# A change to a kernel

A Trainium2 kernel in raw Bass for eight cores. Each change is traced through the code before it is run; then its result is given, and at the end why.

## The inputs

From the reference program:

~~~python
D_MODEL = 1024
BATCH = 2
SEQ = 8192
DEPTH = 1
MIX_WIDTH = D_MODEL
ATTN_WIDTH = MIX_WIDTH // 2
SSM_WIDTH = MIX_WIDTH - ATTN_WIDTH
HEAD_DIM = 64
N_Q_HEADS = ATTN_WIDTH // HEAD_DIM
N_KV_HEADS = 2
KV_GROUP = N_Q_HEADS // N_KV_HEADS
WINDOW = 128
BLOCK = 128
ROPE_THETA = 500000.0
ROT_DIM = HEAD_DIM // 4
SSM_GROUP_CH = 16
N_SSM_GROUPS = SSM_WIDTH // SSM_GROUP_CH
SSM_STATE = 64
DT_MIN = 0.001
DT_MAX = 0.1
D_FF = 128 * ((8 * D_MODEL // 3 + 127) // 128)
CONV_WIDTH = 3
NORM_EPS = 1e-5
Q_COLS = N_Q_HEADS * HEAD_DIM
KV_COLS = N_KV_HEADS * HEAD_DIM
IN_COLS = Q_COLS + 2 * KV_COLS + SSM_WIDTH
MASK_VALUE = -1e30
def setup_inputs(seed: int = 0) -> dict:
    key = jax.random.key(seed)
    ks = jax.random.split(key, 28)
    f32 = jnp.float32
    nrm = lambda k, shape, s: jax.random.normal(k, shape, f32) * s
    gain = lambda k, shape: 1.0 + 0.01 * jax.random.normal(k, shape, f32)
    L_, G, P, C = DEPTH, N_SSM_GROUPS, SSM_STATE, SSM_GROUP_CH
    x = jax.random.normal(ks[0], (BATCH, SEQ, D_MODEL), f32)
    lam_im = math.pi * jnp.broadcast_to(jnp.arange(P, dtype=f32), (L_, G, P)) + 0.01 * jax.random.normal(ks[6], (L_, G, P), f32)
    log_step = jax.random.uniform(ks[7], (L_, G), f32, math.log(DT_MIN), math.log(DT_MAX))
    return {
        "x": x,
        "ln1_g": gain(ks[1], (L_, D_MODEL)),
        "w_in": nrm(ks[2], (L_, D_MODEL, IN_COLS), D_MODEL ** -0.5),
        "b_in": nrm(ks[3], (L_, IN_COLS), 0.02),
        "sinks": nrm(ks[4], (L_, N_Q_HEADS), 1.0),
        "lam_re": -0.5 + 0.01 * jax.random.normal(ks[5], (L_, G, P), f32),
        "lam_im": lam_im,
        "log_step": log_step,
        "ssm_b_re": nrm(ks[8], (L_, G, P, C), (2 * C) ** -0.5),
        "ssm_b_im": nrm(ks[9], (L_, G, P, C), (2 * C) ** -0.5),
        "ssm_c_re": nrm(ks[10], (L_, G, C, P), (2 * P) ** -0.5),
        "ssm_c_im": nrm(ks[11], (L_, G, C, P), (2 * P) ** -0.5),
        "ssm_d": nrm(ks[12], (L_, G, C), 1.0),
        "w_glu": nrm(ks[13], (L_, SSM_WIDTH, SSM_WIDTH), SSM_WIDTH ** -0.5),
        "b_glu": nrm(ks[14], (L_, SSM_WIDTH), 0.02),
        "g_attn": gain(ks[15], (L_, ATTN_WIDTH)),
        "g_ssm": gain(ks[16], (L_, SSM_WIDTH)),
        "w_out": nrm(ks[17], (L_, MIX_WIDTH, D_MODEL), MIX_WIDTH ** -0.5),
        "ln2_g": gain(ks[18], (L_, D_MODEL)),
        "w_up": nrm(ks[19], (L_, D_MODEL, 2 * D_FF), D_MODEL ** -0.5),
        "conv_w": nrm(ks[20], (L_, CONV_WIDTH, 2 * D_FF), CONV_WIDTH ** -0.5),
        "conv_b": nrm(ks[21], (L_, 2 * D_FF), 0.02),
        "w_down": nrm(ks[22], (L_, D_FF, D_MODEL), D_FF ** -0.5),
        "lnf_g": gain(ks[23], (D_MODEL,)),
    }
~~~

## The kernel

This version passes the check below. Parts that the changes do not touch are left out, as marked.

~~~python
import math
from contextlib import ExitStack
import numpy as np
import ml_dtypes
import concourse.bass as bass
import concourse.mybir as mybir
from concourse.bass_utils import run_bass_kernel_spmd
F32 = mybir.dt.float32
I32 = mybir.dt.int32
BF = mybir.dt.bfloat16
AF = mybir.ActivationFunctionType
ALU = mybir.AluOpType
AX = mybir.AxisListType
D = 1024
SEQ = 8192
QT = 2048
NH = 8
G = 32
DFF = 2816
NFC = DFF // 128
# ... lines 21 to 23 left out
NTOK = QT + 128
# ... lines 25 to 30 left out
    def up(self, name, event, by=1):
        self.n[name] = self.n.get(name, 0) + by
        self.value[name, event] = self.n[name]
        return by
    def of(self, name, event):
        return 1 if self.known is None else self.known.value[name, event]
    def last(self, name):
        return 1 if self.known is None else self.known.n[name]
SEMS = """consts memo w_in0 w_in1 w_in2 w_in3 w_in4 w_in5 w_vec w_pool x_in0 x_in1 x_in2 sq std rstd hn hn_tp hnT u_acc u_out z_zero
z_tp z_act z_vec acc rope_in0 rope_in1 rope_a rope_b rope_add v_out v_tiles
# ... lines 41 to 50 stand in the diff
PH_P = "ssm_in prep_v prep_a mul_a mul_b comb bx_tp lb kt kt_out t_zero t_put".split()
PH_C = ("ang sin absv cos decay_arg decay coef bu_pre pre swap state st_copy bu rot_v sum_pool scan rot y_acc y_out gelu "
# ... lines 53 to 59 stand in the diff
def build_program(known):
    nc = bass.Bass("TRN2", target_bir_lowering=False)
    cnt = Counts(known)
    def din(name, shape, dt=F32):
        return nc.dram_tensor(name, list(shape), dt, kind="ExternalInput").ap()
    xw = din("xw", [NT, 128, D])
    xo_d = din("xo", [QT, D])
    xh_d = din("xh", [8, D])
    win = din("win", [15, 128, 8 * 128])
    ball_d = din("ball", [128, 11])
    bub_d = din("bub", [128, 512])
    g1_d = din("g1", [128, 8])
    ropec_d = din("ropec", [128, 2304])
    ropes_d = din("ropes", [128, 2304])
    mask_d = din("mask", [128, 512])
    sink_d = din("sinkb", [128, 8])
    flags_d = din("flags", [128, 4])
    identb_d = din("identb", [128, 128], BF)
    swapj_d = din("swapj", [128, 128])
    ones_d = din("onesm", [128, 128])
    lre_d = din("lre", [128, G])
    lim_d = din("lim", [128, G])
    lstep_d = din("lstep", [128, G])
    sgn_d = din("sgn", [128, 1])
    bs1_d = din("bs1", [128, G * 16])
    bs2_d = din("bs2", [128, G * 16])
    cs1_d = din("cs1", [128, G * 16])
    cs2_d = din("cs2", [128, G * 16])
    dsk_d = din("dsk", [128, G])
    jcol_d = din("jcol", [128, NJ])
    wglu_d = din("wglu", [512, 512])
# ... lines 91 to 97 stand in the diff
    wdown_d = din("wdown", [DFF, D])
    lnf_d = din("lnf", [128, D])
    out_d = nc.dram_tensor("out", [QT, D], F32, kind="ExternalOutput").ap()
    hs_d = nc.dram_tensor("hs", [QT, D], F32, kind="Internal").ap()
    gs_d = nc.dram_tensor("gs", [512, 8, NJ], F32, kind="Internal").ap()
    es = ExitStack()
    psum = es.enter_context(nc.psum_tensor("psum", [128, 8, 512], F32))
    ps = [psum[:, i, :] for i in range(8)]
    psb = [p.bitcast(BF) for p in ps]
    psumb = psum[:].rearrange("p a b -> p (a b)").bitcast(BF)
    sem = {s: es.enter_context(nc.semaphore(s)) for s in SEMS}
    def at(name, event):
        return sem[name], cnt.of(name, event)
    def end(name):
        return sem[name], cnt.last(name)
    def up(name, event, by=1):
        return sem[name], cnt.up(name, event, by)
    base = (nc.sbuf_base + 31) // 32 * 32
    top = [0]
    def f32(name, n):
        t = nc.alloc_sbuf_tensor_at(name, [128, n], F32, offset=base + 4 * top[0])
        top[0] += (n + 7) // 8 * 8
        return t[:]
    def bf(name, n):
        t = nc.alloc_sbuf_tensor_at(name, [128, n], BF, offset=base + 4 * top[0])
        top[0] += (n // 2 + 7) // 8 * 8
        return t[:]
    ident_b = bf("ident_b", 128)
# ... lines 126 to 129 left out
    sinkb = f32("sink_s", 8)
    ball = f32("ball_s", 11)
    bub = f32("bub_s", 512)
    g1 = f32("g1_s", 8)
    sgn = f32("sgn_s", 1)
    dsk = f32("dsk_s", G)
# ... lines 136 to 148 stand in the diff
    zf = zflat.bitcast(F32)
    yv = zf.rearrange("p (g t) -> p g t", g=G)
    yq = zf.rearrange("p (c w) -> p c w", c=4)
    ybq = zflat.rearrange("p (c w) -> p c w", c=4)
    YBO = 2 * 8 * NJ
    R_Q = top[0]
    qTt = bf("qT", 4 * 17 * 128).rearrange("p (c t) -> p c t", c=4)
    kTt = bf("kT", 18 * 128)
    Vt = bf("V", 18 * 128).rearrange("p (j n) -> p j n", j=18)
    R_A = top[0]
    winb = bf("winb", 8 * 1920).rearrange("p (c n) -> p c n", c=8)
    hnT = [bf(f"hnT{i}", 8 * 1024).rearrange("p (c t b) -> p c t b", c=8, t=8) for i in range(2)]
    xt = [f32(f"xt{i}", 1024) for i in range(3)]
    hnb = [bf(f"hnb{i}", 1024) for i in range(3)]
    ub = [bf(f"ub{i}", 8 * 512).rearrange("p (g t c) -> p g t c", g=G, t=8) for i in range(2)]
    vT = bf("vT", 1024).rearrange("p (n t b) -> p n t b", t=8, b=16)
# ... lines 165 to 169 left out
    top[0] = R_Q
    wst = [f32(f"wst{i}", 1024) for i in range(6)]
    top[0] = R_A
    mixT = bf("mixT", 8 * QT).rearrange("p (c t) -> p c t", c=8)
    mixH = bf("mixH", 64).rearrange("p (c t) -> p c t", c=8)
    R_B = top[0]
# ... lines 176 to 184 left out
    top[0] = R_Q
# ... lines 186 to 189 left out
    top[0] = R_B
# ... lines 191 to 206 left out
    top[0] = R_XB
    Cd = bf("Cd", 4096).rearrange("p (g n) -> p g n", g=G)
    top[0] = R_P
# ... lines 210 to 213 left out
    assert top[0] <= R_XB
    R_M = R_A + 4 * QT // 2
    top[0] = R_M
    bs1, bs2, cs1, cs2 = (f32(nm, 512).rearrange("p (g c) -> p g c", g=G) for nm in ["bs1_s", "bs2_s", "cs1_s", "cs2_s"])
    Kt = bf("Kt", G * 128).rearrange("p (g n) -> p g n", g=G)
    assert top[0] <= R_B - 32
    SSM_IN = [(pr["lre"], lre_d), (pr["lim"], lim_d), (pr["dt"], lstep_d)] + [
        (t.rearrange("p g c -> p (g c)"), d) for t, d in [(bs1, bs1_d), (bs2, bs2_d), (cs1, cs1_d), (cs2, cs2_d)]]
    top[0] = R_M
    D1 = f32("D1", 8 * 256).rearrange("p (g j) -> p g j", g=8)
    D2 = f32("D2", 8 * 256).rearrange("p (g j) -> p g j", g=8)
    top[0] = R_P
# ... lines 226 to 229 left out
    wv = f32("wv", 2 * NJ).rearrange("p (g j) -> p g j", g=2)
    P1 = [bf(f"P1{i}", 2 * NJ).rearrange("p (g j) -> p g j", g=2) for i in range(2)]
    P2 = [bf(f"P2{i}", 2 * NJ).rearrange("p (g j) -> p g j", g=2) for i in range(2)]
    AB = f32("AB", 16)
    st = f32("st", 8)
    assert top[0] <= 53215, top[0]
# ... lines 236 to 241 stand in the diff
    hn2H = bf("hn2H", 64).rearrange("p (c t) -> p c t", c=8)
    R_H = top[0]
    top[0] = R_B
    gsg = f32("gsg", 8 * 4 * NJ).rearrange("p (t c n) -> p t c n", t=8, c=4)
    grs = f32("grs", 8 * NJ).rearrange("p (t n) -> p t n", t=8)
    gx2 = [f32(f"gx2{i}", 4 * NJ).rearrange("p (c n) -> p c n", c=4) for i in range(2)]
    wstD = f32("wstD", 8 * 256).rearrange("p (c n) -> p c n", c=8)
    xt2 = [f32(f"xr{i}", 1024) for i in range(2)]
    ht2 = [f32(f"ht{i}", 1024) for i in range(2)]
    hb2 = [bf(f"hb{i}", 1024) for i in range(2)]
    st2 = [f32(f"st2{i}", 2) for i in range(2)]
    assert top[0] <= 53215, top[0]
    top[0] = R_Z
# ... lines 255 to 282 stand in the diff
    wout_v = wout_d.rearrange("(c p) n -> p c n", p=128)
    wd_v = wdown_d.rearrange("(f p) n -> p f n", p=128)
    def bc16(t):
        return t.unsqueeze(2).to_broadcast([128, G, 16])
    WCH = [(ch, i % 6) for i, ch in enumerate((6, 7, 8, 9, 4, 14, 0, 10, 1, 11, 2, 12, 3, 13, 5))]
# ... lines 288 to 293 left out
    def jobs_in_slot(i):
        w, t = divmod(i, 8)
# ... lines 296 to 303 left out
    def rope_cols(w, h, cj):
        if cj == 5:
            lo, nn, nt = (4 * h, 8, 4) if w > 5 else (0, 2, 8)
# ... lines 307 to 330 left out
    def pe(e):
# ... lines 332 to 339 left out
        def project_u(t):
            if t == 0:
                for ch in (6, 8):
                    e.wait_ge(*at("w_vec", ch))
                    e.wait_ge(*at("w_pool", ch + 1))
# ... lines 345 to 360 left out
        def project(w, kind, h, n):
            hn = hnT[w % 2]
            if kind == "r":
                cols, num = rope_cols(w, h, n)[0:2]
                for i, (s, ch) in enumerate((("rope_a", n), ("rope_b", 10 + n))):
# ... lines 366 to 370 left out
                    ins.then_inc(*up("acc", b))
            elif kind == "v":
# ... lines 373 to 377 left out
                ins.then_inc(*up("acc", b))
            else:
# ... lines 380 to 384 left out
                ins.then_inc(*up("acc", b))
# ... lines 386 to 398 left out
        def scores(n):
            for h in range(8):
                b0 = 64 * (h // 4)
# ... lines 402 to 473 left out
        for k in range(4):
# ... lines 475 to 484 left out
            e.matmul(ps[0][:, 0:8], swapj, AB[:, 8:16], start=True, stop=True).then_inc(*up("swap", k))
# ... lines 486 to 493 left out
        e.wait_ge(*end("w_glu"))
        def glu(t):
            for m in range(4):
                k = t * 4 + m
                if k >= 6:
                    e.wait_ge(*at("gate", k - 6))
# ... lines 500 to 502 left out
                ins.then_inc(*up("glu", k))
        glu(0)
        for t in range(8):
            if t + 1 < 8:
                glu(t + 1)
            e.wait_ge(*at("gsq", t))
            if t >= 2:
                e.wait_ge(*at("gms", t - 2))
            for kc in range(4):
                ins = e.matmul(ps[6 + t % 2][:, 0:NJ], onesm, gx2[t % 2][:, kc, :], start=(kc == 0), stop=(kc == 3))
            ins.then_inc(*up("gss", t))
        e.wait_ge(*end("w_out"))
        e.wait_ge(*end("mix_s"))
        e.wait_ge(*end("mix_h"))
        def oproj(n):
            for hf in range(2):
                if n > 0:
                    e.wait_ge(*at("res", (n - 1, hf)))
                for f in range(8):
                    if n == 0:
                        ins = e.matmul(ps[4 + hf][0:8, :], mixH[:, f, :], woutb[:, f, hf * 512:(hf + 1) * 512], start=(f == 0), stop=(f == 7))
                    else:
                        ins = e.matmul(ps[4 + hf], mixT[:, f, (n - 1) * 128:n * 128], woutb[:, f, hf * 512:(hf + 1) * 512], start=(f == 0), stop=(f == 7))
                ins.then_inc(*up("proj", (n, hf)))
        oproj(0)
        for n in range(17):
            if n + 1 < 17:
                oproj(n + 1)
            r = 8 if n == 0 else 128
            e.wait_ge(*at("res_hn", n))
            if n >= 2:
                e.wait_ge(*at("hn2T", n - 2))
            for c in range(8):
                ins = e.transpose(psb[6 + n % 2][:, c * r:(c + 1) * r], hb2[n % 2][0:r, c * 128:(c + 1) * 128], ident_b[0:r, 0:r])
# ... lines 537 to 572 stand in the diff
                for f in range(NFC):
                    ins = e.matmul(ps[(n % 2) * 2 + hf], actT[:, f, n * 128:(n + 1) * 128], wdb[:, f, hf * 512:(hf + 1) * 512], start=(f == 0), stop=(f == NFC - 1))
                ins.then_inc(*up("down", (n, hf)))
    def act(e):
        e.wait_ge(*end("consts"))
        e.wait_ge(*end("memo"))
        def square(t):
# ... lines 580 to 583 left out
            e.activation(hnb[s], xt[s], AF.Square, scale=1.0 / 32, accum_out=sst[s][:, 0:1]).then_inc(*up("sq", t))
            e.wait_ge(*at("sq", t))
            e.activation(sst[s][:, 1:2], sst[s][:, 0:1], AF.Sqrt, bias=epst).then_inc(*up("std", t))
        def turned(t):
            w = t // 8
            e.wait_ge(*at("hn_tp", t))
            if t >= 16:
                e.wait_ge(*at("u_acc", t - 16))
                if t % 8 == 0 and w - 2 in last_job:
                    e.wait_ge(*at("acc", last_job[w - 2]))
            e.activation(hnT[w % 2][:, :, t % 8, :], psb[6 + t % 2].rearrange("p (c t) -> p c t", c=8), AF.Copy).then_inc(*up("hnT", t))
        square(0)
        for i in range(NT + 1):
# ... lines 597 to 600 left out
            for w, c in z_slot(i):
                k = 4 * w + c
                if k % 2 == 0:
                    e.wait_ge(*at("z_tp", k))
                    e.activation(Z[:, c * 8:(c + 1) * 8, 1 + 128 * w:129 + 128 * w], psb[2].rearrange("p (g b) -> p g b", g=8),
                                 AF.Copy).then_inc(*up("z_act", k))
        for s in PH_A:
            e.wait_ge(*end(s))
        def expo(n):
# ... lines 610 to 612 left out
            for h in range(8):
                e.activation(pbf[n % 2][:, h, :], ssb[:, h, :], AF.Exp, bias=negm[:, h:h + 1],
                             accum_out=rsum[:, h:h + 1]).then_inc(*up("expo", (n, h)))
# ... lines 616 to 618 left out
        for n in range(17):
# ... lines 620 to 624 left out
            e.activation(ptb[:, 0:8, :], psb[4].rearrange("p (j q) -> p j q", j=8), AF.Copy).then_inc(*up("pt0", n))
            e.wait_ge(*at("att_sq", n))
            e.activation(arstd, ass, AF.Sqrt, bias=epst).then_inc(*up("att_std", n))
            e.wait_ge(*at("att_tp", n))
            src = psb[7][:, 0:512].rearrange("p (c t b) -> p c t b", c=4, b=16)
            if n == 0:
                e.activation(mixH[:, 0:4, :], src[:, :, :, 15], AF.Copy).then_inc(*up("att_mix", n))
# ... lines 632 to 643 left out
        e.activation(pr["R"], pr["a"], AF.Exp, scale=2048.0).then_inc(*up("prep_a", "R"))
        for nm, x, ab, s_, c_ in (("p", an9, ki9, pw[0][1], pw[0][0]), ("w", pr["th2"], pr["ab"], pr["fB"], pr["fA"])):
# ... lines 646 to 648 left out
            e.activation(c_, ab, AF.Sin, bias=halfpi, scale=-1.0).then_inc(*up("prep_a", ("cos", nm)))
        for i, dst in enumerate((LBx, LB[2], LB[1], LB[0])):
            for hf in range(2):
                k = 2 * i + hf
                e.wait_ge(*at("bx_tp", k))
                e.activation(dst[:, hf * 16:(hf + 1) * 16, :], psumb[:, hf * 2048:(hf + 1) * 2048].rearrange("p (g n) -> p g n", g=16),
                             AF.Copy).then_inc(*up("lb", k))
        for g4 in range(8):
            e.wait_ge(*at("kt", g4))
            e.activation(Kt[0:16, g4 * 4:(g4 + 1) * 4, :], ps[4 + g4 % 4][0:16, :].rearrange("p (g n) -> p g n", g=4),
                         AF.Copy).then_inc(*up("kt_out", g4))
        for s in PH_P:
            e.wait_ge(*end(s))
        def tables(k):
# ... lines 663 to 670 left out
            e.activation(C1[i], C1[i], AF.Sin, bias=halfpi, scale=-1.0).then_inc(*up("cos", k))
# ... lines 672 to 681 left out
        def gate(t):
            for m in range(4):
                k = t * 4 + m
                e.wait_ge(*at("glu", k))
                e.activation(gsg[:, t, m, :], ps[k % 6][:, 0:NJ], AF.Sigmoid, bias=bglu[:, m:m + 1]).then_inc(*up("gate", k))
        gate(0)
        for t in range(8):
            if t + 1 < 8:
                gate(t + 1)
            e.wait_ge(*at("gated", t))
            if t >= 2:
                e.wait_ge(*at("gss", t - 2))
            e.activation(gx2[t % 2], gsg[:, t, :, :], AF.Square, scale=512.0 ** -0.5).then_inc(*up("gsq", t))
        e.wait_ge(*at("gms", 7))
# ... lines 696 to 701 stand in the diff
        for n in range(17):
            if n + 1 < 17:
                root2(n + 1)
            e.wait_ge(*at("res_tp", n))
            if n == 0:
                e.activation(hn2H, psb[6][:, 0:64].rearrange("p (c t) -> p c t", c=8), AF.Copy).then_inc(*up("hn2T", n))
            else:
                e.activation(hn2T[:, :, (n - 1) * 128:n * 128], psb[6 + n % 2].rearrange("p (c t) -> p c t", c=8),
# ... lines 710 to 749 stand in the diff
        e.wait_ge(*end("consts"))
        def weight(ch, s):
            e.wait_ge(*at(f"w_in{s}", ch))
            e.tensor_tensor(winb[:, :, ch * 128:(ch + 1) * 128], wst[s].rearrange("p (c n) -> p c n", c=8),
                            g1.unsqueeze(2).to_broadcast([128, 8, 128]), ALU.mult).then_inc(*up("w_vec", ch))
        def norm(t):
# ... lines 756 to 760 left out
        def u_out(t):
# ... lines 762 to 765 left out
            e.scalar_tensor_tensor(ub[w % 2][:, :, t % 8, :], bub.rearrange("p (g c) -> p g c", g=G), flags[:, w // 2:w // 2 + 1],
                                   ps[t % 2].rearrange("p (g c) -> p g c", g=G), ALU.mult, ALU.add).then_inc(*up("u_out", t))
        def rope(w, h, cj):
# ... lines 769 to 780 left out
            for s, ps_b, dst, bias, tab in (("rope_a", b, tA, ball[:, cj:cj + 1], c_), ("rope_b", b + 1, tB, ball[:, 5 + cj:6 + cj], s_)):
                e.wait_ge(*at("acc", ps_b))
# ... lines 783 to 785 left out
                e.scalar_tensor_tensor(o, x, bias, tab, ALU.add, ALU.mult).then_inc(*up(s, (w, h, cj)))
        for ch in (6, 8):
            weight(ch, {6: 0, 8: 2}[ch])
        norm(0)
        for i in range(NT + 1):
# ... lines 791 to 800 left out
            for w, kind, h, n in jobs_in_slot(i):
                if kind == "r":
                    rope(w, h, n)
                elif kind == "v":
                    b = acc_at["v_out", (w, h)]
                    e.wait_ge(*at("acc", b))
# ... lines 807 to 809 left out
                    e.tensor_scalar(dst.rearrange("p n t b -> p t n b"), ps[4 + b % 2][:, 0:num].rearrange("p (t n b) -> p t n b", t=nt, b=16),
                                    ball[:, 10:11], None, ALU.add).then_inc(*up("v_out", (w, h)))
                else:
                    b = acc_at["v_tiles", (w, h)]
                    e.wait_ge(*at("acc", b))
# ... lines 815 to 818 left out
        def softmax(n):
            mk = maskt[:, 0:256] if n == 1 else maskt[:, 256:512]
            for k in range(4):
# ... lines 822 to 824 left out
                e.scalar_tensor_tensor(ssb[:, 2 * k:2 * k + 2, :], ps[k].rearrange("p (h k) -> p h k", h=2), 0.125,
                                       mk.unsqueeze(1).to_broadcast([128, 2, 256]), ALU.mult, ALU.add).then_inc(*up("masked", (n, k)))
# ... lines 827 to 833 left out
            e.tensor_tensor(esk, sinkb, negm, ALU.add).then_inc(*up("esk", n))
            e.wait_ge(*at("esk_exp", n))
            e.tensor_tensor(den, rsum, esk, ALU.add).then_inc(*up("den", n))
# ... lines 837 to 839 left out
        for n in range(17):
# ... lines 841 to 853 left out
            e.scalar_tensor_tensor(attb, att, 1.0 / 512, att, ALU.mult, ALU.mult, accum_out=ass).then_inc(*up("att_sq", n))
# ... lines 855 to 863 left out
        def step(ins, event=None):
# ... lines 865 to 928 left out
        for i in range(14):
# ... lines 930 to 935 left out
            if i < 8:
                if i >= 2:
                    e.wait_ge(*at("bx_tp", i - 2))
                e.tensor_tensor(xb[i % 2], x1, second(i), ALU.add if i in (2, 3) else ALU.subtract).then_inc(*up("comb", i))
# ... lines 940 to 949 left out
        def angles(k):
# ... lines 951 to 960 left out
            e.scalar_tensor_tensor(x, ki.bitcast(I32), -TWO_PI, x, ALU.mult, ALU.add).then_inc(*up("ang", (k, 2)))
            e.wait_ge(*at("ang", (k, 2)))
            e.tensor_scalar(x, x, PI, -PI, ALU.min, ALU.max).then_inc(*up("ang", (k, 3)))
        def earlier(k):
# ... lines 965 to 970 left out
            for gi in range(8):
                e.wait_ge(*at("bu_pre", (k, gi // 2)))
                F = ps[gi // 2][:, gi % 2 * 256:gi % 2 * 256 + 256]
                for i, dd in enumerate((D1, D2)):
# ... lines 975 to 977 left out
                    e.scalar_tensor_tensor(junk, F, 1.0, dd[:, gi, ::-1], ALU.mult, ALU.mult,
                                           accum_out=AB[:, 8 * i + gi:8 * i + gi + 1]).then_inc(*up("pre", (k, gi, i)))
            e.wait_ge(*at("swap", k))
            e.scalar_tensor_tensor(st, ps[0][:, 0:8], sgn[:, 0:1], AB[:, 0:8], ALU.mult, ALU.add).then_inc(*up("state", k))
            e.wait_ge(*at("state", k))
        def rotate(q):
# ... lines 984 to 986 left out
            e.tensor_tensor(tm1[q % 2], ps[q % 2].rearrange("p (g j) -> p g j", g=2), C1[i][:, 2 * j:2 * j + 2, 1:NJ], ALU.mult).then_inc(*up("rot_v", (q, 0)))
# ... lines 988 to 990 left out
            e.tensor_tensor(tm2, ps[2 + q % 2].rearrange("p (g j) -> p g j", g=2), S1[i][:, 2 * j:2 * j + 2, 1:NJ], ALU.mult).then_inc(*up("rot_v", (q, 1)))
        def scan(q):
# ... lines 993 to 998 left out
            for n in range(2):
                g = 2 * q + n
                e.tensor_tensor_scan(wv[:, n, 1:NJ], p["rho8"][:, g:g + 1].to_broadcast([128, 256]), tm1[q % 2][:, n, :], st[:, 2 * j + n:2 * j + n + 1],
                                     ALU.mult, ALU.add).then_inc(*up("scan", (q, n)))
# ... lines 1003 to 1008 left out
        def y_out(q):
            for j in range(2):
                g = 2 * q + j
                e.wait_ge(*at("y_acc", (q, j)))
                e.scalar_tensor_tensor(yv[:, g, 0:NJ], Z[:, g, 768:1025], dsk[:, g:g + 1], ps[4 + (q % 2) * 2 + j][:, 0:NJ],
                                       ALU.mult, ALU.add).then_inc(*up("y_out", (q, j)))
# ... lines 1015 to 1030 left out
        def mean(t):
            e.wait_ge(*at("gss", t))
            e.tensor_copy(grs[:, t, :], ps[6 + t % 2][:, 0:NJ]).then_inc(*up("gms", t))
        for t in range(8):
            e.wait_ge(*at("gate", 4 * t + 3))
            e.tensor_tensor(gsg[:, t, :, :], gsg[:, t, :, :], yq[:, :, t * NJ:(t + 1) * NJ], ALU.mult).then_inc(*up("gated", t))
# ... lines 1037 to 1039 left out
        e.wait_ge(*at("gstd", "all"))
        for t in range(8):
            e.reciprocal(grs[:, t, :], grs[:, t, :]).then_inc(*up("grs", t))
# ... lines 1043 to 1045 left out
        e.tensor_tensor(mixH[:, 4:8, :], gsg[:, :, :, 0].rearrange("p t c -> p c t"),
                        grs[:, :, 0].unsqueeze(1).to_broadcast([128, 4, 8]), ALU.mult).then_inc(*up("mix_h", "all"))
        def resid(n):
            s = n % 2
            r = 8 if n == 0 else 128
            e.wait_ge(*at(f"xr_in{s}", n))
            if n >= 2:
                e.wait_ge(*at(f"hs_out{s}", n - 2) if n > 2 else at("res_hn", 0))
                e.wait_ge(*at("res_tp", n - 2))
            for hf in range(2):
# ... lines 1056 to 1093 stand in the diff
        for n in range(16):
            s = n % 2
            e.wait_ge(*at(f"hr_in{s}", n))
            if n >= 2:
                e.wait_ge(*at(f"out_w{s}", n - 2))
            for hf in range(2):
# ... lines 1100 to 1108 stand in the diff
            e.scalar_tensor_tensor(ob[s], ob[s], st3[s][:, 1:2], lnf, ALU.mult, ALU.mult).then_inc(*up("fin_out", n))
    def normed(e, t):
        e.wait_ge(*at("grs", t))
        e.tensor_tensor(mixT.rearrange("p c (j t) -> p c j t", t=8)[:, 4:8, :, t], gsg[:, t, :, 1:NJ],
                        grs[:, t, 1:NJ].unsqueeze(1).to_broadcast([128, 4, 256]), ALU.mult).then_inc(*up("mix_s", t))
    def pool(e):
        e.wait_ge(*end("consts"))
        for ch, s in WCH:
            if ch in (6, 8):
                continue
            e.wait_ge(*at(f"w_in{s}", ch))
            e.tensor_tensor(winb[:, :, ch * 128:(ch + 1) * 128], wst[s].rearrange("p (c n) -> p c n", c=8),
                            g1.unsqueeze(2).to_broadcast([128, 8, 128]), ALU.mult).then_inc(*up("w_pool", ch))
        e.memset(Z[:, :, 0:1], 0.0).then_inc(*up("z_zero", "all"))
        for i in range(NT + 1):
            for w, kind, h, n in jobs_in_slot(i):
                if kind != "r":
                    continue
# ... lines 1127 to 1130 left out
                e.tensor_tensor(dst.rearrange("p n t b -> p t n b"), a, b, ALU.add).then_inc(*up("rope_add", (w, h, n)))
# ... lines 1132 to 1135 left out
        e.memset(TT, 0.0).then_inc(*up("t_zero", "all"))
# ... lines 1137 to 1146 left out
        for k in range(4):
            for q in range(4 * k, 4 * k + 4):
                e.wait_ge(*at("rot_v", (q, 1)))
                e.tensor_tensor(tm1[q % 2], tm1[q % 2], tm2, ALU.add).then_inc(*up("sum_pool", q))
            if k > 0:
                widen(e, k - 1)
        widen(e, 3)
        for s in PH_C:
            e.wait_ge(*end(s))
        for hf in range(2):
            e.wait_ge(*at("wg_in", ("g", hf)))
            e.tensor_copy(wglub[:, :, hf * 256:(hf + 1) * 256], wstD[:, 0:4, :]).then_inc(*up("w_glu", hf))
# ... lines 1159 to 1169 stand in the diff
                      yq[:, k, 0:8 * NJ].rearrange("p (t n) -> p t n", t=8)).then_inc(*up("y_bf", k))
    def v4(t):
        return t.rearrange("p (g t c) -> p g t c", g=16, t=8)
    def factors(i, second):
        gs = slice(i % 2 * 16, i % 2 * 16 + 16)
        k = i // 2
# ... lines 1176 to 1181 left out
    def sp(e):
        for dst, src in CONSTS[0:4]:
            e.dma_start(out=dst, in_=src).then_inc(*up("consts", "all", 16))
# ... lines 1185 to 1189 left out
        def wload(i):
            ch, s = WCH[i]
# ... lines 1192 to 1194 left out
            e.dma_start(out=wst[s], in_=win[ch]).then_inc(*up(f"w_in{s}", ch, 16))
# ... lines 1196 to 1199 left out
        for dst, src in CONSTS[4:]:
            e.dma_start(out=dst, in_=src).then_inc(*up("consts", "all", 16))
# ... lines 1202 to 1213 left out
        for dst, src in SSM_IN:
            e.dma_start(out=dst, in_=src).then_inc(*up("ssm_in", "all", 16))
        e.wait_ge(*end("kt_out"))
        e.wait_ge(*end("t_zero"))
        for s in range(8):
            e.dma_start(out=TT[s * 16:(s + 1) * 16, :, s * 16:128], in_=Kt[0:16, :, 0:128 - s * 16]).then_inc(*up("t_put", "all", 16))
# ... lines 1220 to 1225 left out
                e.dma_start(out=dst[t], in_=yv[t * 16:(t + 1) * 16, 8 * k:8 * k + 8, 0:NJ]).then_inc(*up("g_out", k, 16))
            e.wait_ge(*at("g_out", k))
            e.dma_start(out=yq[:, k, 0:8 * NJ], in_=gs_d[128 * k:128 * k + 128].rearrange("c t n -> c (t n)")).then_inc(*up("y_in", k, 16))
        for s in PH_C:
            e.wait_ge(*end(s))
        for hf in range(2):
# ... lines 1232 to 1237 stand in the diff
        def rload(n):
            if n >= 2:
                e.wait_ge(*at("res", (n - 2, 1)))
            if n == 0:
                e.dma_start(out=xt2[0][0:8], in_=xh_d).then_inc(*up("xr_in0", n, 16))
            else:
                e.dma_start(out=xt2[n % 2], in_=xo_d[(n - 1) * 128:n * 128, :]).then_inc(*up(f"xr_in{n % 2}", n, 16))
        for n in range(17):
            rload(n)
            if n > 0:
                e.wait_ge(*at("res", (n, 1)))
                e.dma_start(out=hs_d[(n - 1) * 128:n * 128, :], in_=ht2[n % 2]).then_inc(*up(f"hs_out{n % 2}", n, 16))
        for s in PH_D:
            e.wait_ge(*end(s))
        for fc in range(NFC):
# ... lines 1253 to 1265 stand in the diff
            e.dma_start(out=hr[n % 2], in_=hs_d[n * 128:(n + 1) * 128, :]).then_inc(*up(f"hr_in{n % 2}", n, 16))
            if n >= 1:
                e.wait_ge(*at("fin_out", n - 1))
                e.dma_start(out=out_d[(n - 1) * 128:n * 128, :], in_=ob[(n - 1) % 2]).then_inc(*up(f"out_w{(n - 1) % 2}", n - 1, 16))
        e.wait_ge(*at("fin_out", 15))
        e.dma_start(out=out_d[15 * 128:16 * 128, :], in_=ob[1]).then_inc(*up("out_w1", 15, 16))
        e.wait_ge(*end("out_w0"))
        e.wait_ge(*end("out_w1"))
# ... lines 1274 to 1290 left out
def _host_inputs(inp):
# ... lines 1292 to 1295 left out
    def pcol(v):
        return np.ascontiguousarray(np.asarray(v, f32).reshape(-1, 128).T)
# ... lines 1298 to 1316 left out
    shared = dict(
# ... lines 1318 to 1322 left out
    sinks = np.asarray(inp["sinks"], f32)[0]
    shared["sinkb"] = np.ascontiguousarray(np.broadcast_to(sinks[None, :], (128, 8))).astype(f32)
    lre = np.asarray(inp["lam_re"], f32)[0].T
    lim = np.asarray(inp["lam_im"], f32)[0].T
    shared["lre"] = np.ascontiguousarray(np.concatenate([lre, lre], 0))
    shared["lim"] = np.ascontiguousarray(np.concatenate([lim, lim], 0))
    shared["lstep"] = np.ascontiguousarray(np.broadcast_to(np.asarray(inp["log_step"], f32)[0][None, :], (128, G))).astype(f32)
    shared["sgn"] = np.concatenate([-np.ones((64, 1), f32), np.ones((64, 1), f32)], 0)
    bre = np.asarray(inp["ssm_b_re"], f32)[0].transpose(1, 0, 2).reshape(64, G * 16)
    bim = np.asarray(inp["ssm_b_im"], f32)[0].transpose(1, 0, 2).reshape(64, G * 16)
    shared["bs1"] = np.ascontiguousarray(np.concatenate([bre, bim], 0))
    shared["bs2"] = np.ascontiguousarray(np.concatenate([bim, bre], 0))
    cre = np.asarray(inp["ssm_c_re"], f32)[0].transpose(2, 0, 1).reshape(64, G * 16)
    cim = np.asarray(inp["ssm_c_im"], f32)[0].transpose(2, 0, 1).reshape(64, G * 16)
    shared["cs1"] = np.ascontiguousarray(np.concatenate([cre, cim], 0))
    shared["cs2"] = np.ascontiguousarray(np.concatenate([cim, cre], 0))
    dsk = np.asarray(inp["ssm_d"], f32)[0].T
    shared["dsk"] = np.ascontiguousarray(np.tile(dsk, (8, 1)))
    shared["jcol"] = np.ascontiguousarray(np.broadcast_to(np.arange(257, dtype=f32)[None, :], (128, 257)))
    shared["wglu"] = np.ascontiguousarray(np.asarray(inp["w_glu"], f32)[0])
# ... lines 1343 to 1349 stand in the diff
    shared["cw"] = np.ascontiguousarray(cwv.T.reshape(44, 128, 3).transpose(1, 0, 2).reshape(128, 132))
    shared["cb"] = pcol(inp["conv_b"][0])
    shared["wdown"] = np.ascontiguousarray(np.asarray(inp["w_down"], f32)[0])
    shared["lnf"] = np.ascontiguousarray(np.broadcast_to(np.asarray(inp["lnf_g"], f32)[None, :], (128, D))).astype(f32)
    perm = (np.arange(16)[None, :] * 8 + np.arange(8)[:, None]).reshape(-1)
# ... lines 1355 to 1358 left out
    m_gen = np.where(band, 0.0, -1e30).astype(f32)
    m_first = np.where(band & (kj >= 128), 0.0, -1e30).astype(f32)
# ... lines 1361 to 1365 left out
    for c in range(8):
        b, q = divmod(c, 4)
        xwv = np.zeros((8, 1024, D), f32)
# ... lines 1369 to 1383 left out
        for b0 in (0, 64):
# ... lines 1385 to 1394 left out
def kernel(**inputs):
# ... lines 1396 to 1399 left out
    res = run_bass_kernel_spmd(nc, maps, core_ids=list(range(8)))
# ... lines 1401 to 1405 left out
~~~

## The check

Each version is built for the chip and then run in the instruction-level simulator with its race detector on. The run must end, and the outputs must be finite and agree with the reference within bounds. A version can fail by a data race, a semaphore race, a deadlock, NaN or inf, wrong values, a read of memory that it has not written, or a refusal by the build. The simulator fills memory that was never written with NaN and refuses most reads of bytes that still belong to an earlier tile.

## Change 1, to the kernel above

~~~diff
--- before.py
+++ after.py
@@ -41,10 +41,10 @@
 score masked mx neg expo esk esk_exp den rden pT pt0 pt1 pv att att_sq att_std att_rstd att_hn att_tp att_mix
 ssm_in prep_v prep_a mul_a mul_b comb bx_tp lb kt kt_out t_zero t_put
 ang sin absv cos decay_arg decay coef bu_pre pre swap state st_copy bu rot_v sum_pool scan rot y_acc y_out gelu g_out y_in y_bf
-wg_in w_glu w_out glu gate gated gsq gss gms gstd grs mix_s mix_h xr_in0 xr_in1 proj res res_sq res_std
+wg_in g2_in w_glu w_out glu gate gated gsq gss gms gstd grs mix_s mix_h xr_in0 xr_in1 proj res res_sq res_std
 res_rstd res_hn res_tp hn2T hs_out0 hs_out1
-wu_in wu halo up up_halo_out up_out conv_g conv_v silu act_out
-lnf_in wd_in0 wd_in1 wd_pool wd_act hr_in0 hr_in1 down fin fin_sq fin_std fin_rstd fin_out out_w0 out_w1""".split()
+wu_in wu halo halo_out up evac tap halo_tap silu act_out wd_in wd
+lnf_in hr_in0 hr_in1 down fin fin_sq fin_std fin_rstd fin_out out_w0 out_w1""".split()
 PH_A = "w_vec w_pool sq std rstd hn hn_tp hnT u_acc u_out z_zero z_tp z_act z_vec acc rope_a rope_b rope_add v_out v_tiles".split()
 PH_B = ("score masked mx neg expo esk esk_exp den rden pT pt0 pt1 pv att att_sq att_std att_rstd att_hn "
         "att_tp att_mix").split()
@@ -53,7 +53,7 @@
         "g_out y_in y_bf").split()
 PH_D = ("w_glu w_out glu gate gated gsq gss gms gstd grs mix_s mix_h proj res res_sq res_std "
         "res_rstd res_hn res_tp hn2T hs_out0 hs_out1").split()
-PH_E = "wu halo up up_halo_out up_out conv_g conv_v silu act_out".split()
+PH_E = "wu halo halo_out up evac tap halo_tap silu act_out wd".split()
 NT = 64
 NZ = 1026
 NJ = 257
@@ -91,7 +91,7 @@
     bglu_d = din("bglu", [128, 4])
     wout_d = din("wout", [D, D])
     gmix_d = din("gmix", [128, 8])
-    g2_d = din("g2", [128, 8])
+    g2_d = din("g2", [128, D])
     wup_d = din("wup", [NFC, 128, 8 * 256])
     cw_d = din("cw", [128, 44 * 3])
     cb_d = din("cb", [128, 44])
@@ -136,13 +136,12 @@
     jcol = f32("jcol_s", NJ)
     bglu = f32("bglu_s", 4)
     gmix = f32("gmix_s", 8)
-    g2 = f32("g2_s", 8)
     cw = f32("cw_s", 132)
     cb = f32("cb_s", 44)
     halfpi = f32("halfpi", 1)
     epst = f32("epst", 1)
     CONSTS = [(ident_b, identb_d), (g1, g1_d), (flags, flags_d), (bub, bub_d), (ball, ball_d), (swapj, swapj_d), (onesm, ones_d), (maskt, mask_d), (sinkb, sink_d), (sgn, sgn_d), (dsk, dsk_d),
-              (jcol, jcol_d), (bglu, bglu_d), (gmix, gmix_d), (g2, g2_d), (cw, cw_d), (cb, cb_d)]
+              (jcol, jcol_d), (bglu, bglu_d), (gmix, gmix_d), (cw, cw_d), (cb, cb_d)]
     R_Z = top[0]
     zflat = bf("Z", G * NZ)
     Z = zflat.rearrange("p (g t) -> p g t", g=G)
@@ -236,6 +235,7 @@
     top[0] = R_Q
     woutb = bf("woutb", 8 * D).rearrange("p (c n) -> p c n", c=8)
     wglub = bf("wglub", 4 * 512).rearrange("p (c n) -> p c n", c=4)
+    g2 = f32("g2_s", D)
     assert top[0] <= R_A
     top[0] = R_B
     hn2T = bf("hn2T", 8 * QT).rearrange("p (c t) -> p c t", c=8)
@@ -255,28 +255,23 @@
     actT = bf("actT", NFC * QT).rearrange("p (f t) -> p f t", f=NFC)
     assert top[0] <= R_A
     top[0] = R_H
+    wdb = bf("wdb", NFC * D).rearrange("p (f n) -> p f n", f=NFC)
+    assert top[0] <= 53215, top[0]
+    top[0] = R_A
+    accg = [f32(f"accg{i}", 512) for i in range(3)]
+    accv = [f32(f"accv{i}", 512) for i in range(3)]
     wus = f32("wus", 8 * 256).rearrange("p (c n) -> p c n", c=8)
     wub = [bf(f"wub{i}", 8 * 256).rearrange("p (c n) -> p c n", c=8) for i in range(2)]
-    Gb = [f32("Gb0", QT + 2), None]
-    Vb = [f32("Vb0", QT + 2), None]
-    assert top[0] <= 53215, top[0]
-    top[0] = R_A
-    Gb[1] = f32("Gb1", QT + 2)
-    Vb[1] = f32("Vb1", QT + 2)
-    accg = f32("accg", QT)
-    accv = f32("accv", QT)
+    wds = f32("wds", D)
+    hcol = [f32(f"hcol{i}", 4) for i in range(2)]
     assert top[0] <= R_B
     top[0] = R_B
-    wdb = bf("wdb", NFC * D).rearrange("p (f n) -> p f n", f=NFC)
-    wds = [f32(f"wds{i}", 2 * D).rearrange("p (f n) -> p f n", f=2) for i in range(2)]
     lnf = f32("lnf_s", D)
-    assert top[0] <= 53215, top[0]
-    top[0] = R_A
     hr = [f32(f"hr{i}", D) for i in range(2)]
     ob = [f32(f"ob{i}", D) for i in range(2)]
     osq = bf("osq", D)
     st3 = [f32(f"st3{i}", 2) for i in range(2)]
-    assert top[0] <= R_B
+    assert top[0] <= R_H
     flag2 = flags[:, 2:3]
     cw3 = cw.rearrange("p (c k) -> p c k", k=3)
     wglu_v = wglu_d.rearrange("(c p) n -> p c n", p=128)
@@ -537,36 +532,30 @@
             ins.then_inc(*up("res_tp", n))
         for s in PH_D:
             e.wait_ge(*end(s))
-        for fc in range(NFC):
-            w = wub[fc % 2]
+        def halo(fc):
             e.wait_ge(*at("wu", fc))
+            if fc > 0:
+                e.wait_ge(*at("tap", (4 * fc - 3, 0, 1)))
             for gv in range(2):
-                wc = slice(gv * 128, (gv + 1) * 128)
-                if fc > 0:
-                    e.wait_ge(*at("up_halo_out", (fc - 1, gv)))
                 for dc in range(8):
-                    ins = e.matmul(ps[4 + gv][:, 0:2], w[:, dc, wc], hn2H[:, dc, 6:8], start=(dc == 0), stop=(dc == 7))
-                ins.then_inc(*up("halo", (fc, gv)))
-                for tc in range(4):
-                    if tc >= 2:
-                        e.wait_ge(*at("up_out", (fc, gv, tc - 2)))
-                    elif fc > 0:
-                        e.wait_ge(*at("up_out", (fc - 1, gv, tc + 2)))
-                    for dc in range(8):
-                        ins = e.matmul(ps[gv * 2 + tc % 2], w[:, dc, wc], hn2T[:, dc, tc * 512:(tc + 1) * 512], start=(dc == 0), stop=(dc == 7))
-                    ins.then_inc(*up("up", (fc, gv, tc)))
+                    ins = e.matmul(ps[0][:, 2 * gv:2 * gv + 2], wub[fc % 2][:, dc, gv * 128:(gv + 1) * 128], hn2H[:, dc, 6:8], start=(dc == 0), stop=(dc == 7))
+            ins.then_inc(*up("halo", fc))
+        halo(0)
+        for k in range(4 * NFC):
+            fc, c = divmod(k, 4)
+            if c == 3 and fc + 1 < NFC:
+                halo(fc + 1)
+            for gv in range(2):
+                if k >= 4:
+                    e.wait_ge(*at("tap", (k - 3 if c < 3 else k - 4, gv, 1)))
+                if c == 0 and gv == 0:
+                    e.wait_ge(*at("halo_out", fc))
+                for dc in range(8):
+                    ins = e.matmul(ps[4 * gv + c], wub[fc % 2][:, dc, gv * 128:(gv + 1) * 128], hn2T[:, dc, c * 512:(c + 1) * 512], start=(dc == 0), stop=(dc == 7))
+                ins.then_inc(*up("up", (k, gv)))
         for s in PH_E:
             e.wait_ge(*end(s))
         for n in range(16):
-            if n == 0:
-                for f2 in range(NFC // 2):
-                    e.wait_ge(*at("wd_pool" if f2 % 2 == 0 else "wd_act", f2))
-                    for hf in range(2):
-                        for f in (2 * f2, 2 * f2 + 1):
-                            ins = e.matmul(ps[hf], actT[:, f, 0:128], wdb[:, f, hf * 512:(hf + 1) * 512], start=(f == 0), stop=(f == NFC - 1))
-                        if f2 == NFC // 2 - 1:
-                            ins.then_inc(*up("down", (0, hf)))
-                continue
             for hf in range(2):
                 if n >= 2:
                     e.wait_ge(*at("fin", (n - 2, hf)))
@@ -696,6 +685,10 @@
         e.activation(grs, grs, AF.Sqrt, bias=epst).then_inc(*up("gstd", "all"))
         def root2(n):
             r = 8 if n == 0 else 128
+            e.wait_ge(*at("res", (n, 1)))
+            if n >= 2:
+                e.wait_ge(*at("res_tp", n - 2))
+            e.activation(hb2[n % 2][0:r], ht2[n % 2][0:r], AF.Square, scale=1.0 / 32, accum_out=st2[n % 2][0:r, 0:1]).then_inc(*up("res_sq", n))
             e.wait_ge(*at("res_sq", n))
             e.activation(st2[n % 2][0:r, 1:2], st2[n % 2][0:r, 0:1], AF.Sqrt, bias=epst[0:r]).then_inc(*up("res_std", n))
         root2(0)
@@ -710,40 +703,40 @@
                              AF.Copy).then_inc(*up("hn2T", n))
         for s in PH_D:
             e.wait_ge(*end(s))
-        def wu(fc):
-            e.wait_ge(*at("wu_in", fc))
+        def evac(k):
+            fc, c = divmod(k, 4)
+            for gv, acc in enumerate((accg, accv)):
+                ch = fc + gv * NFC
+                e.wait_ge(*at("up", (k, gv)))
+                if k >= 3:
+                    e.wait_ge(*at("act_out", k - 3))
+                e.activation(acc[k % 3], ps[4 * gv + c], AF.Identity, bias=cb[:, ch:ch + 1], scale=cw3[:, ch, 2:3]).then_inc(*up("evac", (k, gv)))
+        def silu(k):
+            e.wait_ge(*at("tap", (k, 0, 1)))
+            e.activation(accg[k % 3], accg[k % 3], AF.Silu).then_inc(*up("silu", k))
+        def halo_out(fc):
+            e.wait_ge(*at("halo", fc))
             if fc >= 2:
-                e.wait_ge(*at("up", (fc - 2, 1, 3)))
-            for dc in range(8):
-                ins = e.activation(wub[fc % 2][:, dc, :], wus[:, dc, :], AF.Copy, scale=g2[:, dc:dc + 1])
-            ins.then_inc(*up("wu", fc))
-        def silu(fc):
-            e.wait_ge(*at("conv_g", (fc, 2)))
-            e.activation(Gb[fc % 2][:, 2:QT + 2], accg, AF.Silu).then_inc(*up("silu", fc))
-        wu(0)
-        for fc in range(NFC):
-            if fc + 1 < NFC:
-                wu(fc + 1)
-            for gv in range(2):
-                d = Gb[fc % 2] if gv == 0 else Vb[fc % 2]
-                e.wait_ge(*at("halo", (fc, gv)))
-                if fc >= 2:
-                    e.wait_ge(*(at("act_out", fc - 2) if gv == 0 else at("conv_v", (fc - 2, 2))))
-                e.activation(d[:, 0:2], ps[4 + gv][:, 0:2], AF.Copy, scale=flag2).then_inc(*up("up_halo_out", (fc, gv)))
-                for tc in range(4):
-                    e.wait_ge(*at("up", (fc, gv, tc)))
-                    e.activation(d[:, 2 + tc * 512:2 + (tc + 1) * 512], ps[gv * 2 + tc % 2], AF.Copy).then_inc(*up("up_out", (fc, gv, tc)))
-            if fc >= 1:
-                silu(fc - 1)
-        silu(NFC - 1)
+                e.wait_ge(*at("halo_tap", (fc - 2, 1, 1)))
+            e.activation(hcol[fc % 2], ps[0][:, 0:4], AF.Copy, scale=flag2).then_inc(*up("halo_out", fc))
+        halo_out(0)
+        for k in range(4 * NFC):
+            evac(k)
+            if k >= 1:
+                silu(k - 1)
+            if k % 4 == 2 and k // 4 + 1 < NFC:
+                halo_out(k // 4 + 1)
+        silu(4 * NFC - 1)
         for s in PH_E:
             e.wait_ge(*end(s))
-        for f2 in range(1, NFC // 2, 2):
-            e.wait_ge(*at("wd_in1", f2))
-            e.activation(wdb[:, 2 * f2:2 * f2 + 2, :], wds[1], AF.Copy).then_inc(*up("wd_act", f2))
         for n in range(16):
+            s = n % 2
+            e.wait_ge(*at("fin", (n, 1)))
+            if n > 0:
+                e.wait_ge(*at("fin_sq", n - 1))
+            e.activation(osq, ob[s], AF.Square, scale=1.0 / 32, accum_out=st3[s][:, 0:1]).then_inc(*up("fin_sq", n))
             e.wait_ge(*at("fin_sq", n))
-            e.activation(st3[n % 2][:, 1:2], st3[n % 2][:, 0:1], AF.Sqrt, bias=epst).then_inc(*up("fin_std", n))
+            e.activation(st3[s][:, 1:2], st3[s][:, 0:1], AF.Sqrt, bias=epst).then_inc(*up("fin_std", n))
     def dve(e):
         e.memset(halfpi, 0.5 * PI).then_inc(*up("memo", "halfpi"))
         e.memset(epst, EPS).then_inc(*up("memo", "epst"))
@@ -1056,38 +1049,37 @@
                 cols = slice(hf * 512, (hf + 1) * 512)
                 e.wait_ge(*at("proj", (n, hf)))
                 e.tensor_tensor(ht2[s][0:r, cols], ps[4 + hf][0:r, :], xt2[s][0:r, cols], ALU.add).then_inc(*up("res", (n, hf)))
-            e.wait_ge(*at("res", (n, 1)))
-            e.scalar_tensor_tensor(hb2[s][0:r], ht2[s][0:r], 1.0 / D, ht2[s][0:r], ALU.mult, ALU.mult, accum_out=st2[s][0:r, 0:1]).then_inc(*up("res_sq", n))
-            e.wait_ge(*at("res_sq", n))
             e.wait_ge(*at("res_std", n))
             e.reciprocal(st2[s][0:r, 1:2], st2[s][0:r, 1:2]).then_inc(*up("res_rstd", n))
             e.wait_ge(*at("res_rstd", n))
-            e.tensor_scalar(hb2[s][0:r], ht2[s][0:r], st2[s][0:r, 1:2], None, ALU.mult).then_inc(*up("res_hn", n))
+            e.scalar_tensor_tensor(hb2[s][0:r], ht2[s][0:r], st2[s][0:r, 1:2], g2[0:r], ALU.mult, ALU.mult).then_inc(*up("res_hn", n))
+        e.wait_ge(*at("g2_in", "all"))
         for n in range(17):
             resid(n)
         for s in PH_D:
             e.wait_ge(*end(s))
-        def fin(fc):
-            e.wait_ge(*at("silu", fc))
-            e.wait_ge(*at("conv_v", (fc, 2)))
-            e.tensor_tensor(actT[:, fc, :], Gb[fc % 2][:, 2:QT + 2], accv, ALU.mult).then_inc(*up("act_out", fc))
-        def conv(fc):
+        pflat = psum[:].rearrange("p a b -> p (a b)")
+        def taps(k, gv):
+            fc, c = divmod(k, 4)
+            ch = fc + gv * NFC
+            a = (accg, accv)[gv][k % 3]
+            b0 = 2048 * gv + 512 * c
+            e.wait_ge(*at("evac", (k, gv)))
+            if c == 0:
+                h = hcol[fc % 2][:, 2 * gv:2 * gv + 2]
+                e.wait_ge(*at("halo_out", fc))
+                e.scalar_tensor_tensor(a[:, 0:2], h, cw3[:, ch, 0:1], a[:, 0:2], ALU.mult, ALU.add).then_inc(*up("halo_tap", (fc, gv, 0)))
+                e.wait_ge(*at("halo_tap", (fc, gv, 0)))
+                e.scalar_tensor_tensor(a[:, 0:1], h[:, 1:2], cw3[:, ch, 1:2], a[:, 0:1], ALU.mult, ALU.add).then_inc(*up("halo_tap", (fc, gv, 1)))
+                e.wait_ge(*at("halo_tap", (fc, gv, 1)))
+            for i in range(2):
+                lo = i + 1 if c == 0 else 0
+                e.scalar_tensor_tensor(a[:, lo:512], pflat[:, b0 + lo - i - 1:b0 + 511 - i], cw3[:, ch, 1 - i:2 - i], a[:, lo:512],
+                                       ALU.mult, ALU.add).then_inc(*up("tap", (k, gv, i)))
+                e.wait_ge(*at("tap", (k, gv, i)))
+        for k in range(4 * NFC):
             for gv in range(2):
-                src, acc, name = (Gb[fc % 2], accg, "conv_g") if gv == 0 else (Vb[fc % 2], accv, "conv_v")
-                ch = fc + gv * NFC
-                e.wait_ge(*at("up_out", (fc, gv, 3)))
-                if gv == 1 and fc > 0:
-                    e.wait_ge(*at("act_out", fc - 1))
-                e.tensor_scalar(acc, src[:, 2:QT + 2], cw3[:, ch, 2:3], cb[:, ch:ch + 1], ALU.mult, ALU.add).then_inc(*up(name, (fc, 0)))
-                e.wait_ge(*at(name, (fc, 0)))
-                e.scalar_tensor_tensor(acc, src[:, 1:QT + 1], cw3[:, ch, 1:2], acc, ALU.mult, ALU.add).then_inc(*up(name, (fc, 1)))
-                e.wait_ge(*at(name, (fc, 1)))
-                e.scalar_tensor_tensor(acc, src[:, 0:QT], cw3[:, ch, 0:1], acc, ALU.mult, ALU.add).then_inc(*up(name, (fc, 2)))
-        for fc in range(NFC):
-            if fc >= 1:
-                fin(fc - 1)
-            conv(fc)
-        fin(NFC - 1)
+                taps(k, gv)
         for s in PH_E:
             e.wait_ge(*end(s))
         e.wait_ge(*end("lnf_in"))
@@ -1100,9 +1092,6 @@
                 cols = slice(hf * 512, (hf + 1) * 512)
                 e.wait_ge(*at("down", (n, hf)))
                 e.tensor_tensor(ob[s][:, cols], ps[s * 2 + hf], hr[s][:, cols], ALU.add).then_inc(*up("fin", (n, hf)))
-            e.wait_ge(*at("fin", (n, 1)))
-            e.scalar_tensor_tensor(osq, ob[s], 1.0 / D, ob[s], ALU.mult, ALU.mult, accum_out=st3[s][:, 0:1]).then_inc(*up("fin_sq", n))
-            e.wait_ge(*at("fin_sq", n))
             e.wait_ge(*at("fin_std", n))
             e.reciprocal(st3[s][:, 1:2], st3[s][:, 1:2]).then_inc(*up("fin_rstd", n))
             e.wait_ge(*at("fin_rstd", n))
@@ -1159,11 +1148,27 @@
         for hf in range(4):
             e.wait_ge(*at("wg_in", ("o", hf)))
             e.tensor_tensor(woutb[:, :, hf * 256:(hf + 1) * 256], wstD, gmix.unsqueeze(2).to_broadcast([128, 8, 256]), ALU.mult).then_inc(*up("w_out", hf))
-        for s in PH_D + PH_E:
-            e.wait_ge(*end(s))
-        for f2 in range(0, NFC // 2, 2):
-            e.wait_ge(*at("wd_in0", f2))
-            e.tensor_copy(wdb[:, 2 * f2:2 * f2 + 2, :], wds[0]).then_inc(*up("wd_pool", f2))
+        for s in PH_D:
+            e.wait_ge(*end(s))
+        def weight_up(fc):
+            e.wait_ge(*at("wu_in", fc))
+            if fc >= 2:
+                e.wait_ge(*at("up", (4 * fc - 5, 1)))
+            e.tensor_copy(wub[fc % 2], wus).then_inc(*up("wu", fc))
+        def weight_down(f):
+            e.wait_ge(*at("wd_in", f))
+            e.tensor_copy(wdb[:, f, :], wds).then_inc(*up("wd", f))
+        weight_up(0)
+        weight_up(1)
+        for k in range(4 * NFC):
+            fc, c = divmod(k, 4)
+            if c == 0:
+                weight_down(fc)
+            if c == 1 and 0 < fc < NFC - 1:
+                weight_up(fc + 1)
+            e.wait_ge(*at("silu", k))
+            e.wait_ge(*at("tap", (k, 1, 1)))
+            e.tensor_tensor(actT[:, fc, c * 512:(c + 1) * 512], accg[k % 3], accv[k % 3], ALU.mult).then_inc(*up("act_out", k))
     def widen(e, k):
         e.wait_ge(*at("y_in", k))
         e.tensor_copy(ybq[:, k, YBO:YBO + 8 * 258].rearrange("p (t n) -> p t n", t=8)[:, :, 0:NJ],
@@ -1232,6 +1237,7 @@
             if hf:
                 e.wait_ge(*at("w_glu", hf - 1))
             e.dma_start(out=wstD[:, 0:4, :], in_=wglu_v[:, :, hf * 256:(hf + 1) * 256]).then_inc(*up("wg_in", ("g", hf), 16))
+        e.dma_start(out=g2, in_=g2_d).then_inc(*up("g2_in", "all", 16))
         for hf in range(4):
             e.wait_ge(*(at("w_out", hf - 1) if hf else at("w_glu", 1)))
             e.dma_start(out=wstD, in_=wout_v[:, :, hf * 256:(hf + 1) * 256]).then_inc(*up("wg_in", ("o", hf), 16))
@@ -1253,13 +1259,12 @@
             if fc:
                 e.wait_ge(*at("wu", fc - 1))
             e.dma_start(out=wus.rearrange("p c n -> p (c n)"), in_=wup_d[fc]).then_inc(*up("wu_in", fc, 16))
+            if fc:
+                e.wait_ge(*at("wd", fc - 1))
+            e.dma_start(out=wds, in_=wd_v[:, fc, :]).then_inc(*up("wd_in", fc, 16))
         for s in PH_E:
             e.wait_ge(*end(s))
         e.dma_start(out=lnf, in_=lnf_d).then_inc(*up("lnf_in", "all", 16))
-        for f2 in range(NFC // 2):
-            if f2 >= 2:
-                e.wait_ge(*at("wd_pool" if f2 % 2 == 0 else "wd_act", f2 - 2))
-            e.dma_start(out=wds[f2 % 2], in_=wd_v[:, 2 * f2:2 * f2 + 2, :]).then_inc(*up(f"wd_in{f2 % 2}", f2, 16))
         for n in range(16):
             if n >= 2:
                 e.wait_ge(*at("fin", (n - 2, 1)))
@@ -1343,7 +1348,7 @@
     shared["bglu"] = pcol(inp["b_glu"][0])
     shared["wout"] = np.ascontiguousarray(np.asarray(inp["w_out"], f32)[0])
     shared["gmix"] = pcol(np.concatenate([np.asarray(inp["g_attn"], f32)[0], np.asarray(inp["g_ssm"], f32)[0]]))
-    shared["g2"] = pcol(inp["ln2_g"][0])
+    shared["g2"] = np.ascontiguousarray(np.broadcast_to(np.asarray(inp["ln2_g"], f32)[0][None, :], (128, D))).astype(f32)
     wu = np.asarray(inp["w_up"], f32)[0].reshape(8, 128, 2, NFC, 128)
     shared["wup"] = np.ascontiguousarray(wu.transpose(3, 1, 0, 2, 4).reshape(NFC, 128, 2048))
     cwv = np.asarray(inp["conv_w"], f32)[0]
~~~

### Trace

1. Hunks in order.
   - SEMS and PH_E: eight names dropped, seven added (`g2_in halo_out evac tap halo_tap wd_in wd`).
   - `g2` becomes a [128, 1024] row tile after `wglub`, no longer in CONSTS. The host array follows.
   - Layout: `wdb` at R_H; `accg`, `accv`, `wus`, `wub`, `wds`, `hcol` at R_A; `lnf`, `hr`, `ob`, `osq`, `st3` at R_B.
   - PE: halo into bank 0 columns 0:4, up chunks into bank `4*gv+c`, first down block made ordinary.
   - ACT: squares for both norms, `evac`, in-place `silu`, `halo_out`.
   - DVE: `g2` folded into `res_hn`, taps read from PSUM.
   - Pool: weight casts and the gate product. SP: loads of `g2` and of single `wds` rows.

2. Space, in 4-byte words. At R_Q: 4096 + 1024 + 1024 = 6144, against qT 4352 + kT 1152 + V 1152 = 6656. At R_A: 3072 + 2048 + 2048 + 1024 + 16 = 8208, against mixT 8192 + mixH 32 = 8224, so 64 bytes spare. At R_H: R_H = R_B + 8224 and `wdb` is 11264, so the end is R_B + 19488. The phase D set at R_B is 8224 + 2056 + 2064 + 2048 + 2048 + 2048 + 1024 + 16 = 19528 and passes the same 53215 assert. At R_B the last set is 1024 + 2048 + 2048 + 512 + 16 = 5648, below 8224. All asserts hold.

3. Are reused bytes still live? `g2` occupies R_Q+5120 to 6144, and its DMA follows SP's `for s in PH_C` waits. Tables in lines 186 to 189 are left out. `actT` ends at R_Z+22528 = R_Q+6112, so it covers most of `g2`. Its writer, Pool, first waits all of PH_D, which contains `res_hn`, the last reader of `g2`. `wdb` covers grs through st2; PH_D contains `hs_out0`, `hs_out1` and `res_tp`. `hn2T` and `hn2H` lie below `wdb`. `lnf` and `hr` overwrite `hn2T` only after SP waits PH_E, which has `up` and `halo`.

4. Second norm. ACT `root2(n)` waits `res (n,1)` and, from n=2, `res_tp n-2`, then writes `hb2[n%2]` as scratch and st2 column 0. DVE writes `hb2` after `res_std n`, which follows `res_sq n`. The scratch write is therefore finished first. Does `ht2` get overwritten under the square? `resid(n+2)` waits `res_tp n`, behind `res_hn`, `res_std` and `res_sq`. Cycle check: `root2(n+1)` needs `res (n+1,1)`; PE issues `oproj(n+1)` before the transposes of n, and DVE finishes `resid(n)` from `root2(n)`, already run. It also needs `res_tp(n-1)`, whose `hn2T(n-3)` is older on ACT. No cycle.
   The scale 1/32 squares to 1/1024, the old mean. `g2[0:r]` runs along columns like `hb2`, matching the former per-row scale of `wub` after the transpose.

5. PE up banks. For k≥4, up(k,gv) waits `at("tap", (k - 3 if c < 3 else k - 4, gv, 1))`. A bank c holding chunk k-4 is read by evac(k-4), taps(k-4), and for c<3 by taps(k-3), whose slice starts at b0-1 or b0-2. Trip k=4: bank 0 needs tap(1). Trip k=7: bank 3 needs tap(3), and tap(4) has c=0 with `lo=i+1`, staying in bank 0. Trip k=87 waits tap(83), likewise. Evac precedes each tap through `at("evac", (k, gv))`. Writes and old reads are ordered.

6. Can ACT and DVE read one bank at once? The Trainium skill's PSUM page counts read against read as a collision. Taps(k) touch banks c and c-1 of their half (c=0 only bank 0). ACT may be ahead by evac(k+1) or evac(k+2); evac(k+3) waits `act_out k`, which needs both taps of k. For c=1: taps 1,0; evac banks 2,3. For c=2: taps 2,1; evac 3,0. For c=3: taps 3,2; evac 0,1. For c=0: tap 0; evac 1,2. Never a shared bank.

7. Halo in bank 0. PE issues halo(fc+1) before up(4fc+3), after `tap (4fc+1,0,1)`, the last reader of bank 0's old data. Up(4fc+4,0) waits `halo_out fc+1`. At the start nothing is pending, since PH_D was awaited. The gv=1 group's start clears written bits but not data, and the gv=0 group has already ended, so columns 0:2 survive. `hcol[fc%2]` is rewritten after `halo_tap (fc-2,1,1)`, its last reader.

8. Convolution values. Evac gives cw2·x+cb. Tap i=0 uses `cw3[:, ch, 1:2]` with x shifted by one; i=1 uses column 0 shifted by two. Lengths for c=0: 511 and 510 on both sides; otherwise 512. Halo: a[0:2] gains cw0 times x[-2], x[-1]; a[0] gains cw1·x[-1]. That completes outputs 0 and 1. Each dependent step waits the previous increment. Each tap has one PSUM tensor plus one SBUF tensor, legal for VectorE; fp32 offsets are aligned, and the advanced page allows reads over several banks.

9. Rings `accg[k%3]`, `accv[k%3]`: evac(k) waits `act_out k-3`, whose product reads both. Silu in place waits `tap (k,0,1)`, and Pool waits `silu k` and `tap (k,1,1)`. Evac(0..2) first write these tiles before DVE reads them.

10. Weights. `weight_up(fc)` waits `up (4fc-5,1)`: fc=2 gives 3, the last chunk of fc=0, the same `wub` slot. The loop calls it for fc+1 = 2..21, and 0 and 1 run up front. SP reloads `wus` after `wu fc-1` and `wds` after `wd fc-1`, so each DMA semaphore has one transfer in flight.
    Deadlock candidate: halo(fc+1) on PE needs `wu fc+1`, made in Pool trip 4fc+1 after act_out(4fc). That needs silu(4fc), issued after evac(4fc+1), hence up(4fc+1), before the halo. ACT's `halo_out(fc+1)` comes after evac(4fc+2) and up(4fc+2) also precedes. SP: wus fc+1 is reached after `wd fc-1`, Pool trip 4fc-4. All waits point backwards.

11. Final norm and down. PE waits `wd` and `act_out` through PH_E, then n=0 and 1 take banks 0 to 3 fresh, later ones wait `fin`. ACT's square waits `fin (n,1)`; DVE overwrites `ob` only after `fin_std n`. Column 1 of `st3[s]` for n is written after fin(n), which waited `out_w n-2`, behind `fin_out n-2`. `osq` reuse waits `fin_sq n-1`.

12. Operands and counts. Pool touches SBUF only. `tap` reaches 352, the same count `wu_in` already reaches with 22×16. Scale and bias pointers are [128,1]. All starts are partition 0.

13. Weighing: no fault found. The riskiest access is the tap that reads the last columns of the neighbouring bank while PE refills; `at("tap", (k - 3 if c < 3 else k - 4, gv, 1))` closes it. Remaining doubt lies in left-out tables near `g2`. The forecast is that the version passes.

Verdict before the run: it passes the check (chance of passing: 88 in 100).

### Result

The version passed the check. It also gave the right result on a Trainium2 chip.

## Why change 1 passed

A near version failed with a semaphore race:

~~~text
SemaphoreRace: Pool (I-13266) waits for semaphore $188 wg_in >= 32, which can be met by SP (I-13989) (incremented it to 32) and also by SP (I-13990) (incremented it to 48): on hardware the wait may pass after either.
~~~

From that version to this one:

~~~diff
--- before.py
+++ after.py
@@ -42,5 +42,5 @@
 ssm_in prep_v prep_a mul_a mul_b comb bx_tp lb kt kt_out t_zero t_put
 ang sin absv cos decay_arg decay coef bu_pre pre swap state st_copy bu rot_v sum_pool scan rot y_acc y_out gelu g_out y_in y_bf
-wg_in w_glu w_out glu gate gated gsq gss gms gstd grs mix_s mix_h xr_in0 xr_in1 proj res res_sq res_std
+wg_in g2_in w_glu w_out glu gate gated gsq gss gms gstd grs mix_s mix_h xr_in0 xr_in1 proj res res_sq res_std
 res_rstd res_hn res_tp hn2T hs_out0 hs_out1
 wu_in wu halo halo_out up evac tap halo_tap silu act_out wd_in wd
@@ -1054,5 +1054,5 @@
             e.wait_ge(*at("res_rstd", n))
             e.scalar_tensor_tensor(hb2[s][0:r], ht2[s][0:r], st2[s][0:r, 1:2], g2[0:r], ALU.mult, ALU.mult).then_inc(*up("res_hn", n))
-        e.wait_ge(*at("wg_in", "g2"))
+        e.wait_ge(*at("g2_in", "all"))
         for n in range(17):
             resid(n)
@@ -1238,5 +1238,5 @@
                 e.wait_ge(*at("w_glu", hf - 1))
             e.dma_start(out=wstD[:, 0:4, :], in_=wglu_v[:, :, hf * 256:(hf + 1) * 256]).then_inc(*up("wg_in", ("g", hf), 16))
-        e.dma_start(out=g2, in_=g2_d).then_inc(*up("wg_in", "g2", 16))
+        e.dma_start(out=g2, in_=g2_d).then_inc(*up("g2_in", "all", 16))
         for hf in range(4):
             e.wait_ge(*(at("w_out", hf - 1) if hf else at("w_glu", 1)))
~~~

The near version broke at the load of `g2` on SP. It is issued just after the two gate-weight loads and just before the `wout` loads. In the near version all of these raised one semaphore, `wg_in`.

The message says Pool's wait for `wg_in >= 32` could be met by the increment to 32 or by the one to 48. In that code 16 and 32 belong to `("g", 0)` and `("g", 1)`, and 48 belongs to the `g2` load. The Pool wait is therefore `e.wait_ge(*at("wg_in", ("g", hf)))` for hf=1. Nothing stood between the `("g", 1)` load and the `g2` load on SP, so both could be in flight on one count. The DMA page gives the rule: with two DMAs in flight sharing a semaphore, early engine completions of the later one can fill the count, so Pool could cast `wstD` before its bytes landed.

`.then_inc(*up("g2_in", "all", 16))` gives the load its own count, and DVE waits for it by `at("g2_in", "all")`. The remaining `wg_in` loads are each issued only after SP waits for the cast of the load before: `w_glu`, then `w_out`. So one `wg_in` transfer is in flight at a time.

The trace in hindsight. One sentence of step 3 is false: `wdb` does not cover grs through st2. By step 2's own numbers it ends at R_B + 19488, 24 words before the end of `hb2`, and st2 begins only at R_B + 19512. The slip is harmless, because it claims more overlap than there is. The forecast rested mainly on the bank, ring and deadlock steps 5 to 10, and those reasons hold. The risk shown by the near run was not traced: step 1 lists `g2_in` and step 3 only places the `g2` load after the PH_C waits. Step 10's "each DMA semaphore has one transfer in flight" was argued for `wus` and `wds` alone; the wait on `g2_in` and its separation from `wg_in` were never examined. Step 3 left the tables of the left-out lines open; the simulator pass and the right result on the chip show no failure there in these runs.

To carry over. When a change inserts a DMA into a chain of loads on one queue, check whether it shares their semaphore and whether a wait separates it from the load before; if some wait on a shared semaphore counts the load before but not the new one, and the new one is ordered neither after that wait nor after the increments it counts, order it so or give it its own semaphore and its own wait at the consumer.
